# A change to a kernel

A Trainium2 kernel in raw Bass. Each change is traced through the code before it is run; then its result is given, and at the end why.

## The inputs

From the reference program:

~~~python
D_MODEL = 1024
BATCH = 1
SEQ = 1024
DEPTH = 1
D_MIX = D_MODEL
D_CONV = D_MIX // 2
CONV_GROUPS = 8
D_GLA = D_MIX - D_CONV
GLA_HEADS = 4
HEAD_V = D_GLA // GLA_HEADS
HEAD_K = HEAD_V // 2
D_GLA_K = GLA_HEADS * HEAD_K
GATE_RANK = 16
GATE_NORMALIZER = 16.0
CHUNK = 64
D_FF = 2816
CONV_WIDTH = 3
EPS = 1e-6
SPLIT_SIZES = (D_CONV, D_CONV, D_CONV,
               D_GLA_K, D_GLA_K, D_GLA, D_GLA,
               GATE_RANK, GATE_RANK)
D_IN = sum(SPLIT_SIZES)
N_MIXERS = 2
RMS_EPS = 1e-6
MLA_HEADS = 8
QK_NOPE_DIM = 128
QK_ROPE_DIM = 64
V_HEAD_DIM = 128
Q_LORA_RANK = 384
KV_LORA_RANK = 256
ROPE_THETA = 10000.0
Q_BLOCK = 128
MLA_WIDTH = MLA_HEADS * V_HEAD_DIM
MLA_QK_DIM = QK_NOPE_DIM + QK_ROPE_DIM
MLA_IN_WIDTH = Q_LORA_RANK + KV_LORA_RANK + QK_ROPE_DIM + MLA_WIDTH
HYENA_WIDTH = D_MODEL
HYENA_ORDER = 2
SHORT_CONV = 3
POS_EMB_DIM = 33
POS_BANDS = (POS_EMB_DIM - 1) // 2
FILTER_HIDDEN = 64
N_DIRS = 2
DECAY_TARGET = 1e-2
FAST_DECAY_PCT = 0.3
def setup_inputs(seed=0):
    out = dict(first_inputs(seed))
    for name, value in second_inputs(seed + 1).items():
        if name != "x":
            out[name + "_2"] = value
    return out
def setup_inputs(seed=0):
    import zlib
    import numpy as np
    out = dict(_drawn_inputs(seed))
    spreads = {}
    factors = {'gate_bias_fwd': 4.613,
     'gate_bias_bwd': 4.299,
     'l0_norm_2': 8.0,
     'l0_q_norm_2': 8.0,
     'l0_kv_norm_2': 8.0,
     'final_norm_2': 5.9}
    for name, (base, spread) in spreads.items():
        noise = np.random.default_rng([zlib.crc32(name.encode()), seed]).standard_normal(out[name].shape)
        drawn = base * np.exp(spread * noise) if base else spread * noise
        out[name] = jnp.asarray(drawn.astype(out[name].dtype))
    for name, factor in factors.items():
        out[name] = (out[name] * factor).astype(out[name].dtype)
    return out
~~~

## The kernel

This version passes the check below. Parts that the changes do not touch are left out, as marked.

~~~python
from contextlib import ExitStack
import concourse.bass as bass
from concourse import mybir
ACT = mybir.ActivationFunctionType
ALU = mybir.AluOpType
AX = mybir.AxisListType
F32 = mybir.dt.float32
F32R = mybir.dt.float32r
U8 = mybir.dt.uint8
P = 128
T = 1024
HT = 512
D = 1024
KT = D // P
TT = T // P
FF = 2816
FT = FF // P
HEADS = 4
CH = 64
NCH = T // CH
DMA = 16
EPS = 1e-6
MH = 8
ROPE = 64
QR, KVR = 384, 256
QT, KVT = QR // P, KVR // P
CT = QT + KVT
SOFT = (P + ROPE) ** -0.5
RING = 3
STG = 2
# ... lines 31 to 37 stand in the diff
U_L0 = U_DOWN + 2 * FT
U_ATT = U_L0 + 14
U_LAST = U_ATT + 12
NU = U_LAST + 8
DEEP = 5
BY_ACT = (*range(U_OUT + 2, U_L0 + 5),)
KINDS = ("P1", "P2", "P6", "P5", "P7", "P4", "P3")
SW_ORDER = [(q + back, kind) for q in range(SP, FT + 1)
            for back, kind in ((0, "P1"), (-1, "P4"), (0, "P2"), (-1, "P3"), (0, "P6"), (0, "P5"), (0, "P7"))
            if SP <= q + back < FT]
SW_TAKEN = [(q + back, part) for q in range(SP, FT + 1) for back, part in ((-1, "C22"), (-1, "C12"), (0, "C11"))
            if SP <= q + back < FT]
SW_MADE = ("T1", "T3", "B11", "B21", "T4", "T2", "B22")
SW_RIGHT = {"P1": "B11", "P2": "B21", "P3": "B22", "P4": "T4", "P5": "T1", "P6": "T2", "P7": "T3"}
L0_SLOTS = (0, 1, 2, 3, 0, 1, 2, 3, 0, 1, 2, 3, 0, 1)
E_CONV = U_CONV
E_OUT = U_OUT
E_L0 = E_OUT + 2 * KT
E_LAST = E_L0 + 14
GLA_AT = {0: "scores0", 2: "scores1", 4: "keys", 6: "values", 10: "sums", 21: "output", 23: "norm"}
C_PRE, C_POST, C_FPRE, C_FPOST, C_L0, C_FIN = (KT * n for n in range(6))
C_CN = 6 * KT
C_HN = C_CN + CT
C_BIAS = C_HN + 1
C_CA = C_BIAS + HEADS
C_CF = C_CA + 12
NC = C_CF + 6 * FT
LINE_PAD = 88
def block_kernel(nc, xT, w_units, cols, w_gate, cos_t, sin_t, ident_t, mask_t, outT):
    ctx = ExitStack()
    with ctx:
        def sem(name):
            return ctx.enter_context(nc.semaphore(name))
        def sb(name, shape, dt=F32):
            return ctx.enter_context(nc.sbuf_tensor(name, shape, dt))
        def over(*tensors):
            with ExitStack() as s:
                return [s.enter_context(nc.sbuf_tensor(*t)) for t in tensors]
        mix = nc.dram_tensor("mix", (12 * P, T), F32, kind="Internal").ap()
        resid1 = nc.dram_tensor("resid1", (KT, P, T), F32, kind="Internal").ap()
        resid2 = nc.dram_tensor("resid2", (KT, P, T), F32, kind="Internal").ap()
        acts = nc.dram_tensor("acts", (FT, P, T), F32, kind="Internal").ap()
        gates = nc.dram_tensor("gates", (MH, P, T), F32, kind="Internal").ap()
        heads = nc.dram_tensor("heads", (MH, P, T), F32, kind="Internal").ap()
        col = sb("col", [P, NC])
        idn = sb("idn", [P, P])
        ones = sb("ones", [P, P])
        epsc = sb("epsc", [P, 2])
        mask = sb("mask", [P, 2, HT], U8)
        stat = sb("stat", [P, 4, 4])
        dec = sb("dec", [P, 2, NCH])
        sb("to_line", [P, LINE_PAD])
        wstage = sb("wstage", [P, STG, 8, P])
        wh = sb("wh", [P, RING, 8, P], F32R)
        wl = sb("wl", [P, RING, 8, P], F32R)
        rstd = sb("rstd", [P, T])
        root = sb("root", [P, T])
        sq = sb("sq", [P, 2, T])
        xin, = over(("xin", [P, KT, T], F32))
        ko, vt, ki, kq, gc, qi, conv, prod = over(
            ("ko", [P, T], F32), ("vt", [P, T], F32), ("ki", [P, T], F32), ("kq", [P, T], F32),
            ("gc", [P, T], F32), ("qi", [P, T], F32), ("conv", [P, T], F32), ("prod", [P, T], F32))
        yo, = over(("yo", [P, KT, T], F32))
        yoh, = over(("yoh", [P, KT, T], F32R))
        _f, sw3 = over(("pad12", [P, 6, T], F32), ("sw3", [P, 8, P], F32R))
        ch, gspill = over(("ch", [P, CT, T], F32R), ("gspill", [P, 3, T], F32))
        _c, qnh, qnl, qps = over(("pad2", [P, CT, T], F32), ("qnh", [P, 2, HT], F32R),
                                 ("qnl", [P, 2, HT], F32R), ("qps", [P, 2, HT], F32R))
        sb("region1", [P, 8 * T])
        hh, hl = over(("hh", [P, KT, T], F32R), ("hl", [P, KT, T], F32R))
        hhf, hlf = over(("hhf", [P, KT, T], F32), ("hlf", [P, KT, T], F32))
        ybh, ybl = over(("ybh", [P, 4, T], F32R), ("ybl", [P, 4, T], F32R))
        _e, wy = over(("pad9", [P, 8, T], F32), ("wy", [P, 8, 8, P], F32R))
        pth, ptl, vh, vl, pp = over(
            ("pth", [P, TT, HT], F32R), ("ptl", [P, TT, HT], F32R), ("vh", [P, TT, 2 * P], F32R),
            ("vl", [P, TT, 2 * P], F32R), ("pp", [P, 4, T], F32))
        y3, res = over(("y3", [P, KT, T], F32), ("res", [P, KT, T], F32))
        sb("region2", [P, 16 * T])
        yah, yal, cum, m01, lr, wg = over(
            ("yah", [P, 4, T], F32R), ("yal", [P, 4, T], F32R), ("cum", [P, HEADS, T], F32),
            ("m01", [P, T], F32), ("lr", [32, T], F32), ("wg", [32, HEADS, P], F32))
        spill, _y, sgo, _z, spv, scf, scb = over(
            ("spill", [P, 3, T], F32), ("pad3", [P, 4, T], F32), ("sgo", [P, T], F32), ("pad4", [P, HEADS, T], F32),
            ("spv", [P, NCH, P], F32), ("scf", [P, HT], F32), ("scb", [P, HT], F32))
        _w, xr = over(("pad5", [P, 12, T], F32), ("xr", [P, 2, T], F32))
        uu, t3h, t3l, t4l, t1h, t1l, cc = over(
            ("uu", [P, 2, T], F32), ("t3h", [P, 4, HT], F32R), ("t3l", [P, 4, HT], F32R), ("t4l", [P, 4, HT], F32R),
            ("t1h", [P, 4, HT], F32R), ("t1l", [P, 4, HT], F32R), ("cc", [P, 3, T], F32))
        _g, t3f, t4f, _h, t1f = over(("pad13", [P, 4, T], F32), ("t3f", [P, 4, HT], F32), ("t4f", [P, 4, HT], F32),
                                     ("pad14", [P, 2, T], F32), ("t1f", [P, 4, HT], F32))
        _x, wx = over(("pad8", [P, 8, T], F32), ("wx", [P, 4, 8, P], F32R))
        kph, kpl, cost, sint, cl, cq, acc = over(
            ("kph", [P, T], F32R), ("kpl", [P, T], F32R), ("cost", [P, T], F32), ("sint", [P, T], F32),
            ("cl", [P, CT, T], F32R), ("cq", [P, CT, T], F32), ("acc", [P, T], F32))
        _a, _b, knh, knl, rope, qpb = over(
            ("pad6", [P, 4, T], F32), ("pad7", [P, CT, T], F32), ("knh", [P, 2, T], F32R),
            ("knl", [P, 2, T], F32R), ("rope", [P, 2, HT], F32), ("qpb", [P, 2, HT], F32R))
        sb("region3", [P, 15 * T])
        psum = ctx.enter_context(nc.psum_tensor("psum", [P, 8, HT], F32))
        kot, vv, sc = ko, vt, sq[:, 1, :]
        def bank(n):
            return psum[:, n, :]
        def slot(n):
            return psum[:, 2 * n:2 * n + 2, :].rearrange("p a b -> p (a b)")
        def in_slot(n):
            return wh[:, n], wl[:, n]
        EXTRA = ((wx[:, 0], wx[:, 1]), (wx[:, 2], wx[:, 3]))
        DEEP_PLACES = (EXTRA[0], EXTRA[1], in_slot(1), in_slot(2), in_slot(0))
        OUT_PLACES = (in_slot(1), in_slot(2), in_slot(0), *((wy[:, 2 * j], wy[:, 2 * j + 1]) for j in range(4)),
                      in_slot(1), in_slot(2), in_slot(0), EXTRA[0], EXTRA[1], in_slot(1), in_slot(2), in_slot(0),
                      EXTRA[0], EXTRA[1], in_slot(1), in_slot(2), in_slot(0), EXTRA[0])
        def half_slot(n, part):
            return tuple(w[:, n % RING, 4 * part:4 * part + 4] for w in (wh, wl))
        SW_PLACES = {"P1": half_slot(2 * SP - 1, 0), "P2": half_slot(2 * SP - 1, 1),
                     "P6": half_slot(2 * SP, 0), "P5": half_slot(2 * SP, 1),
                     "P7": half_slot(2 * SP + 1, 0), "P4": half_slot(2 * SP + 1, 1), "P3": (sw3[:, 0:4], sw3[:, 4:8])}
        T0, T1 = slice(0, HT), slice(HT, T)
        SW_HIGH = {"B11": hh[:, 0:4, T0], "B21": hh[:, 4:8, T0], "B22": hh[:, 4:8, T1], "T2": hh[:, 0:4, T1],
                   "T1": t1h[:, :, :], "T3": t3h[:, :, :], "T4": yoh[:, 0:4, T0]}
        SW_LOW = {"B11": hl[:, 0:4, T0], "B21": hl[:, 4:8, T0], "B22": hl[:, 4:8, T1], "T2": hl[:, 0:4, T1],
                  "T1": t1l[:, :, :], "T3": t3l[:, :, :], "T4": t4l[:, :, :]}
        SW_FULL = {"B11": yo[:, 0:4, T0], "B21": yo[:, 4:8, T0], "B22": yo[:, 4:8, T1], "T2": yo[:, 0:4, T1],
                   "T1": t1f[:, :, :], "T3": t3f[:, :, :], "T4": t4f[:, :, :]}
        sums_of = {kind: sq[:, n // 2, n % 2 * HT:n % 2 * HT + HT].rearrange("p (k m) -> p k m", k=4)
                   for n, kind in enumerate(("P5", "P6", "P7", "P3"))}
        a_tiles = [(hh, hhf, k) for k in range(4)] + [(hl, hlf, k) for k in range(4)] \
            + [(hh, hhf, k) for k in range(4, 8)] + [(hl, hlf, k) for k in range(4, 7)]
        ain = [f[:, k, T1] for _w, f, k in a_tiles[0::3]]
        ah = [r[:, k, T1] for r, _f, k in a_tiles[1::3]]
        al = [r[:, k, T1] for r, _f, k in a_tiles[2::3]]
        def product_unit(q, kind):
            return U_SW + 7 * (q - SP) + KINDS.index(kind)
        def product_done(q, kind):
            return U_SW + SW_ORDER.index((q, kind)) + 1
        def taken_after(q, part):
            return 2 * SP + SW_TAKEN.index((q, part)) + 1
        def snapped_after(q, n):
            return 3 * (q - SP) + n + 1
        def snap_place(q, n):
            return (root[:, T0], (root[:, T1], rstd[:, T0])[(q - SP) % 2], rstd[:, T1])[n]
        def made(name, piece):
            return 2 * SW_MADE.index(name) + piece + 1
        def loads(u):
            return u if u < U_SW else u - 5 * NS
        def stage(u):
            return wstage[:, loads(u) % STG]
        def staged(u):
            return w_loaded[loads(u) % STG], DMA * (loads(u) // STG + 1)
        def pair_stage(q, s):
            return wstage[:, (U_SW + s) % STG]
        def pair_staged(q, s):
            n = U_SW + 2 * (q - SP) + s
            return w_loaded[n % STG], DMA * (n // STG + 1)
        def product_source(q, kind):
            if kind in sums_of:
# ... lines 193 to 199 stand in the diff
            if u < U_FF + 5:
                return OUT_PLACES[u - U_OUT]
            if u < U_SW:
                return in_slot((u - U_FF + 2) % RING)
            if u < U_DOWN:
                return SW_PLACES[KINDS[(u - U_SW) % 7]]
            if u < U_L0 + 4:
                return DEEP_PLACES[(u - U_DOWN) % DEEP]
            return in_slot(ring(u))
        def place_free(u):
            if u < RING:
                return None
            if U_OUT + 3 <= u < U_OUT + 7:
                return U_OUT
            if u == U_OUT + 7:
                return U_OUT + 1
            if u in (U_OUT + 8, U_OUT + 9):
                return u - 6
            if u in (U_OUT + 10, U_OUT + 11):
                return U_OUT + 1
            if U_OUT + 12 <= u < U_FF + 5:
                return u - DEEP + 1
            if U_FF + 5 <= u < U_FF + 8:
                return u - 3
            if U_SW <= u < U_DOWN:
                q, kind = SP + (u - U_SW) // 7, KINDS[(u - U_SW) % 7]
                if q > SP:
# ... lines 227 to 233 stand in the diff
                return U_L0 + (3 if u == U_L0 + 5 else 4)
            return u - RING + 1
        def dram_unit(u):
            return u if u < U_OUT + KT else u - KT if u < U_SW else u - KT - 5 * NS - (FT if u >= U_DOWN + FT else 0)
        def halves_before(n, half):
            return 2 * KT * (n - 1) + KT * half
        def head_parts(k):
            if k < CT:
                return ch[:, k, :], cl[:, k, :]
            if k < CT + 2:
                return knh[:, k - CT, :], knl[:, k - CT, :]
            return kph[:, :], kpl[:, :]
        def chunk_kv(c):
            q = c // 2
            return bank(4 + 2 * (c % 2) + q // 4)[:, q % 4 * P:q % 4 * P + P]
        w_loaded = [sem(f"w_loaded{i}") for i in range(STG)]
        w_high, w_split, w_act = sem("w_high"), sem("w_split"), sem("w_act")
        unit_done = sem("unit_done")
        col_in, const_in, tile_in = sem("col_in"), sem("const_in"), [sem(f"tile_in{k}") for k in range(KT)]
        ones_set, m01_set, pad_set = sem("ones_set"), sem("m01_set"), sem("pad_set")
        mask_set = sem("mask_set")
        h_hi, h_lo, sq_ready, sq_used = sem("h_hi"), sem("h_lo"), sem("sq_ready"), sem("sq_used")
        root_ready, rstd_ready, evac = sem("root_ready"), sem("rstd_ready"), sem("evac")
        go_silu, spilled = sem("go_silu"), [sem(f"spilled{j}") for j in range(3)]
        gate_done, gate_fn, la_ready, cum_ready = sem("gate_done"), sem("gate_fn"), sem("la_ready"), sem("cum_ready")
        prod_ready, conv_mid, conv_sum = sem("prod_ready"), sem("conv_mid"), sem("conv_sum")
        ya_hi, ya_lo = sem("ya_hi"), sem("ya_lo")
        q_in, k_in, v_in, g_in = sem("q_in"), sem("k_in"), sem("v_in"), [sem("g_in0"), sem("g_in1")]
        gate_evac = sem("gate_evac")
        exp_q, exp_k, to_last, exp_last = sem("exp_q"), sem("exp_k"), sem("to_last"), sem("exp_last")
        qi_ready, ki_ready, to_first = sem("qi_ready"), sem("ki_ready"), sem("to_first")
        kout_ready = sem("kout_ready")
        kt_done, vt_done, kot_ready, vv_ready = sem("kt_done"), sem("vt_done"), sem("kot_ready"), sem("vv_ready")
        kv_done, state_step, sc_done, sc_masked = sem("kv_done"), sem("state_step"), sem("sc_done"), sem("sc_masked")
        sc_ready, o_done, osq_ready, osum_done = sem("sc_ready"), sem("o_done"), sem("osq_ready"), sem("osum_done")
        oroot, o_norm, yb_hi, yb_lo = sem("oroot"), sem("o_norm"), sem("yb_hi"), sem("yb_lo")
        yb_last = sem("yb_last")
        acc_step, half_sum, half_root, half_rstd = sem("acc_step"), sem("half_sum"), sem("half_root"), sem("half_rstd")
        half_tile, norm_sum = sem("half_tile"), sem("norm_sum")
        xr_in = [[sem(f"xr_in{k}{half}") for half in range(2)] for k in range(2)]
        res_scaled, res_ready, res_out = sem("res_scaled"), sem("res_ready"), sem("res_out")
        sw_sum, sw_hi, sw_lo, sw_snap = sem("sw_sum"), sem("sw_hi"), sem("sw_lo"), sem("sw_snap")
        w_sum, val_taken, halves_done = sem("w_sum"), sem("val_taken"), sem("halves_done")
        up_evac, tap_sum, act_silu, a_mul = sem("up_evac"), sem("tap_sum"), sem("act_silu"), sem("a_mul")
        act_out = [sem(f"act_out{j}") for j in range(2)]
        a_hi, a_lo, down_done = sem("a_hi"), sem("a_lo"), sem("down_done")
        y_even, y_odd = sem("y_even"), sem("y_odd")
        rope_in, rope_part, kp_sum, kp_hi, kp_lo = sem("rope_in"), sem("rope_part"), sem("kp_sum"), sem("kp_hi"), sem("kp_lo")
        csq_ready, cacc_step, csum_done, c_root, c_rstd = sem("csq_ready"), sem("cacc_step"), sem("csum_done"), sem("c_root"), sem("c_rstd")
        c_norm, c_hi, c_lo = sem("c_norm"), sem("c_hi"), sem("c_lo")
        gate_silu, gate_out = sem("gate_silu"), [sem(f"gate_out{j}") for j in range(3)]
        piece_done, piece_hi, piece_out = sem("piece_done"), sem("piece_hi"), sem("piece_out")
        qp_part, qp_sum, qp_hi, qp_lo = sem("qp_part"), sem("qp_sum"), sem("qp_hi"), sem("qp_lo")
        s_done, s_max, s_bias, s_exp = sem("s_done"), sem("s_max"), sem("s_bias"), sem("s_exp")
        s_inv, p_ready, t_done, pt_hi, pt_lo = sem("s_inv"), sem("p_ready"), sem("t_done"), sem("pt_hi"), sem("pt_lo")
        pv_done, og_ready = sem("pv_done"), sem("og_ready")
        gate_in, head_out = [sem(f"gate_in{g}") for g in range(2)], [sem(f"head_out{g}") for g in range(2)]
        o_in, oh_ready, ol_ready = [sem("o_in0"), sem("o_in1")], sem("oh_ready"), sem("ol_ready")
        half_done, y_scaled = sem("half_done"), sem("y_scaled")
        def residual_in(m):
            return tile_in[m], DMA * (2 + sum(i % DEEP == m for i in range(2 * FT)))
        fin_half, out_half = sem("fin_half"), sem("out_half")
        fsq_ready, facc_step, fin_ready, out_done = sem("fsq_ready"), sem("facc_step"), sem("fin_ready"), sem("out_done")
        block = ctx.enter_context(nc.Block())
        def wait(eng, s, v):
            if not isinstance(v, int) or v > 0:
                eng.wait_ge(s, v)
        PIECES = (
            ((1, 0, "N1", 6), (2, 0, "R1", 7), (2, 1, "V0", 7), (3, 0, "V1", 6), (3, 1, "K0", 7), (4, 0, "V2", 6),
             (4, 1, "K1", 7), (5, 0, "V3", 6), (5, 1, "N0", 7)),
            ((1, 0, "N1", 6), (3, 0, "K0", 6), (4, 0, "K1", 7), (5, 0, "N0", 6), (6, 0, "R0", 7)))
        AHEAD = ("K0", "K1", "N0", "R0")
        FIRST = ("R0", "N0", "K0", "K1")
        PAIR = len(PIECES[0]) + len(PIECES[1])
        def pieces(pair, par, step, place, last):
            base, found = pair * PAIR + (len(AHEAD) + len(PIECES[0]) * par), []
            for j, (at, where, kind, bk) in enumerate(PIECES[par]):
                if (at, where) == (step, place) and not (last and par and kind in AHEAD):
                    before = max((k + 1 for k in range(j) if PIECES[par][k][3] == bk), default=bk - 7)
                    found.append((base + j, kind, bk, base + before))
# ... lines 314 to 320 left out
        def _(sync):
# ... lines 322 to 329 left out
            def load_pair(q):
                sync.wait_ge(w_split, U_SW if q == SP else product_unit(q - 1, "P4") + 1)
# ... lines 332 to 387 left out
            def load_activation(i):
# ... lines 389 to 394 left out
                else:
                    sync.wait_ge(unit_done, product_done(FT - 1, "P6") if i < 3 else U_DOWN)
# ... lines 397 to 407 left out
            for i in range(2 * FT):
                load_activation(i)
                load_unit(U_DOWN + i)
                if FT + 9 <= i < FT + 9 + KT:
                    move_residual(2, 0, i - FT - 9, resid1, resid2)
            for u in range(U_L0, U_L0 + 7):
# ... lines 414 to 416 left out
            for u in range(U_L0 + 7, NU):
# ... lines 418 to 423 left out
        def _(pool):
# ... lines 425 to 434 left out
            def split_one(u):
                high, low = place(u)
# ... lines 437 to 445 left out
                pool.tensor_tensor(low, stage(u), high.bitcast(F32), ALU.subtract).then_inc(w_split, 1)
# ... lines 447 to 501 left out
            pool.wait_ge(w_split, U_DOWN)
            for u in range(U_DOWN, U_L0 + 4):
                split_one(u)
            pool.wait_ge(half_root, 4)
            split_one(U_L0 + 4)
            pool.wait_ge(h_lo, 5 * KT)
            for u in range(U_L0 + 5, NU):
# ... lines 509 to 514 left out
        def _(pe):
# ... lines 516 to 573 left out
            for u in range(2, U_CONV):
# ... lines 575 to 577 left out
                unit(slot(u % 3), u % RING, H)
# ... lines 579 to 642 left out
            for c in range(12):
                for k in range(KT):
# ... lines 645 to 650 left out
                    mm = products(slot((c + 1) % 2), (U_CONV + c) % RING, k, H, k, k == 0, k == KT - 1)
# ... lines 652 to 656 left out
            def out_half(half, m, ks):
                t = slice(half * HT, half * HT + HT)
                high, low = place(U_OUT + half * KT + m)
# ... lines 660 to 664 left out
                for k in ks:
# ... lines 666 to 668 left out
                    for n, (w, x) in enumerate(((high, xh), (high, xl), (low, xh))):
# ... lines 670 to 718 left out
            def ff_unit(j, count):
                pe.wait_ge(w_split, count + (U_FF + 1))
                pe.wait_ge(up_evac, count - 3)
                unit(slot(j % 4), (j + 2) % RING, H)
# ... lines 723 to 742 left out
            def product(q, kind):
# ... lines 744 to 747 left out
                elif kind == "P2":
                    pe.wait_ge(up_evac, taken_after(q - 2, "C11") if q >= SP + 2 else 2 * q - 3)
                elif kind == "P5":
# ... lines 751 to 753 left out
                else:
                    pe.wait_ge(sw_snap, snapped_after(q, ("P6", "P7", "P4").index(kind)))
                out = bank(second if kind == "P2" else third if kind in ("P5", "P3") else first)
                high, low = SW_PLACES[kind]
                xh, xl = SW_HIGH[SW_RIGHT[kind]], SW_LOW[SW_RIGHT[kind]]
                for k in range(4):
                    if q == SP and k % 2 == 0:
                        pe.wait_ge(sw_lo, made(SW_RIGHT[kind], k // 2))
                    for n, (w, x) in enumerate(((high, xh), (high, xl), (low, xh))):
                        mm = pe.matmul(out, w[:, k, :], x[:, k, :], start=kind in ("P1", "P2", "P5") and k == n == 0,
# ... lines 764 to 767 left out
            def down(half, k, tiles):
                i = half * FT + k
                high, low = DEEP_PLACES[i % DEEP]
                for m in tiles:
                    for n, (w, x) in enumerate(((high, ah), (high, al), (low, ah))):
# ... lines 773 to 778 left out
            for half in range(2):
                for k in range(FT):
                    pe.wait_ge(w_split, U_DOWN + half * FT + k + 1)
# ... lines 782 to 802 left out
            next_layer(2, U_L0, [place(U_L0 + j) for j in range(4)],
                       lambda bk: (y_odd, 4 + bk // 2 + 1) if bk % 2 else (y_even, 4 + bk // 2 + 1), (0, 5), 1,
                       ((acc_step, 12 + 12), (fsq_ready, 2 * KT)))
            fifth_unit(U_L0, 5, (evac, E_L0 + 1))
            for j in range(5, len(L0_SLOTS)):
                pe.wait_ge(w_split, U_L0 + j + 1)
# ... lines 809 to 811 left out
                unit(slot(L0_SLOTS[j]), ring(U_L0 + j), H)
# ... lines 813 to 960 left out
        def _(act):
# ... lines 962 to 1137 left out
            high_tiles(6, 7)
            out_tile(1, 5)
            weight_high(U_FF + 1)
            out_tile(1, 6)
            weight_high(U_FF + 2)
            weight_high(U_FF + 3)
            out_tile(1, 7)
            norm_root(1, 0, 3)
            half_roots(1, 7, 2)
            weight_high(U_FF + 4)
            for k in range(KT):
                residual_tile(1, 1, k, C_FPRE)
            norm_root(1, 1, 0)
            weight_high(U_FF + 5)
            def ff_centre(p, s, counted):
                tap = C_CF + 6 * p + 3 * s + 1
                if s and p >= 2:
                    act.wait_ge(act_out[p % 2], DMA * (p // 2))
                if not s:
                    wait(act, a_mul, p)
                act.activation((cc[:, 0, :], cc[:, 1 + p % 2, :])[s], uu[:, 1 - s, :], ACT.Copy,
                               scale=col[:, tap:tap + 1]).then_inc(conv_mid, 1)
            def old_centre(p, s):
                act.wait_ge(up_evac, 2 * p + s + 1)
                if p == 0 and s == 0:
                    act.wait_ge(half_tile, 1)
                ff_centre(p, s, 0)
            def ff_silu(p):
                act.wait_ge(tap_sum, p * 4 + (2 if p < SP else 4))
                act.activation(cc[:, 0, :], cc[:, 0, :], ACT.Silu).then_inc(act_silu, 1)
            def ff_store(p):
                act.wait_ge(a_mul, p + 1)
                act.dma_start(acts[p], cc[:, 1 + p % 2, :]).then_inc(act_out[p % 2], DMA)
            def down_parts(i, weight_last=False):
                if not weight_last:
                    weight_high(U_DOWN + i)
                act.wait_ge(tile_in[i % DEEP], DMA * (i // DEEP + 2))
                act.wait_ge(unit_done, U_DOWN + i - DEEP + 1 if i >= DEEP else
                            product_done(FT - 1, "P6") if i < 3 else U_DOWN)
                act.activation(ah[i % DEEP], ain[i % DEEP], ACT.Copy).then_inc(a_hi, 1)
                if weight_last:
                    weight_high(U_DOWN + i)
            def right_high(name, after, *free):
                act.wait_ge(sw_sum, after)
                for f in free:
                    act.wait_ge(*f)
                for piece in range(2):
                    k = slice(2 * piece, 2 * piece + 2)
                    act.activation(SW_HIGH[name][:, k, :], SW_FULL[name][:, k, :], ACT.Copy).then_inc(sw_hi, 1)
            def product_high(q, kind):
                u = product_unit(q, kind)
                if kind in sums_of:
                    act.wait_ge(w_sum, 4 * (q - SP) + ("P5", "P6", "P7", "P3").index(kind) + 1)
                else:
                    act.wait_ge(*pair_staged(q, kind == "P4"))
                act.wait_ge(unit_done, place_free(u))
                if (q, kind) == (SP, "P3"):
                    act.wait_ge(sw_lo, 2 * len(SW_MADE))
                act.activation(place(u)[0], product_source(q, kind), ACT.Copy).then_inc(w_act, 1)
            def snap(q, n):
                act.wait_ge(unit_done, product_done(q, ("P1", "P6", "P7")[n]))
                if n == 1 and q >= SP + 2:
                    act.wait_ge(up_evac, taken_after(q - 2, "C12"))
                elif n != 1 and q > SP:
                    act.wait_ge(up_evac, taken_after(q - 1, ("C11", None, "C22")[n]))
                elif n:
                    act.wait_ge(up_evac, 2 * SP)
                act.activation(snap_place(q, n), bank(4 * (q % 2)), ACT.Copy).then_inc(sw_snap, 1)
            def value_taken(q):
                act.wait_ge(unit_done, product_done(q, "P4"))
                act.wait_ge(tap_sum, (q - 1) * 4 + (4 if q == SP else 2))
                act.activation(uu[:, 0, T0], bank(4 * (q % 2)), ACT.Copy).then_inc(val_taken, 1)
            def sw_centre(q, s):
                if s:
                    act.wait_ge(val_taken, q - SP + 1)
                act.wait_ge(up_evac, taken_after(q, "C22" if s else "C12"))
                ff_centre(q, s, 0)
            weight_high(U_FF + 6)
            weight_high(U_FF + 7)
            for p in range(SP - 1):
# ... lines 1218 to 1226 stand in the diff
                if p >= 2:
                    weight_high(U_FF + 2 * p + 5) if p < SP - 2 else product_high(SP, "P2")
                ff_store(p)
            right_high("B11", KT, (halves_done, 1))
            right_high("B21", KT)
            right_high("T4", KT + 4, (sw_lo, made("B11", 1)))
            old_centre(SP - 1, 0)
            product_high(SP, "P6")
            product_high(SP, "P5")
            right_high("T2", KT + 3, (unit_done, U_SW))
            product_high(SP, "P7")
            product_high(SP, "P4")
            snap(SP, 0)
            old_centre(SP - 1, 1)
            right_high("B22", KT)
            snap(SP, 1)
            product_high(SP, "P3")
            product_high(SP + 1, "P1")
            product_high(SP + 1, "P2")
            ff_silu(SP - 1)
            for q in range(SP + 1, FT):
                snap(q - 1, 2)
                product_high(q, "P6")
                product_high(q, "P5")
                snap(q, 0)
                product_high(q, "P7")
                ff_store(q - 2)
                value_taken(q - 1)
                sw_centre(q - 1, 1)
                product_high(q, "P4")
                product_high(q, "P3")
                sw_centre(q - 1, 0)
                snap(q, 1)
                if q + 1 < FT:
                    product_high(q + 1, "P1")
                    product_high(q + 1, "P2")
                ff_silu(q - 1)
            snap(FT - 1, 2)
            down_parts(0)
            ff_store(FT - 2)
            value_taken(FT - 1)
            sw_centre(FT - 1, 1)
            down_parts(1)
            sw_centre(FT - 1, 0)
            down_parts(2)
            ff_silu(FT - 1)
            down_parts(3)
            ff_store(FT - 1)
            down_parts(4)
            def down_tiles(half):
                t = slice(half * HT, half * HT + HT)
                def taken(m):
                    act.wait_ge(*((down_done, half * (KT - 1) + m + 1)))
                    act.activation(yo[:, m, t], bank(m), ACT.Copy).then_inc(y_even, 1)
                def squared(m):
                    if m % 2:
                        act.wait_ge(y_odd, half * 4 + m // 2 + 1)
                    else:
                        act.wait_ge(y_even, half * 4 + m // 2 + 1)
                    if m >= 3:
                        act.wait_ge(acc_step, 12 + half * 6 + m - 2)
                    act.activation(sq[:, m % 2, t] if m else root[:, t], yo[:, m, t], ACT.Square).then_inc(fsq_ready, 1)
                for m in range(0, KT, 2):
                    taken(m)
                    if half and m < 6:
                        squared(m // 2)
                for m in range(3 if half else 0, KT):
                    squared(m)
            for i in range(DEEP, 2 * DEEP):
                down_parts(i)
            act.wait_ge(res_out, 2 * KT * DMA)
            for j in range(2):
                act.wait_ge(act_out[j], FT // 2 * DMA)
            first_residuals(resid1)
            for i in range(2 * DEEP, FT + 4):
                down_parts(i)
            down_tiles(0)
            down_parts(FT + 4)
            half_roots(0, KT - 1, 3)
            for i in range(FT + 5, FT + 8):
# ... lines 1307 to 1312 left out
            for j in range(4):
                weight_high(U_L0 + j)
            down_tiles(1)
            norm_root(2, 0, 1)
            weight_high(U_L0 + 4)
            half_roots(1, 7, 4)
            act.wait_ge(unit_done, U_L0)
# ... lines 1320 to 1481 left out
        def _(dve):
# ... lines 1483 to 1628 left out
            def residual_tile(n, half, k, post, gain):
                t = slice(half * HT, half * HT + HT)
                before = halves_before(n, half)
                low = lambda k: low_of(yo[:, k, t], gain, k, t, KT + before + k + 1)
# ... lines 1633 to 1636 left out
                if k:
                    low(k - 1)
# ... lines 1639 to 1646 left out
                if k == KT - 1:
                    low(k)
# ... lines 1649 to 1659 left out
            out_added(1, 1)
            low_tiles(2, 3)
            out_added(1, 2)
            low_tiles(4, 5)
            out_added(1, 3)
            low_tiles(6, 7)
            for m in range(4, KT - 1):
                out_added(1, m)
            norm_inverse(1, 0)
            half_inverse(1, 2)
            for k in range(KT):
                residual_tile(1, 1, k, C_POST, C_FPRE)
            def half_scaled(out, half, signal):
                t = slice(half * HT, half * HT + HT)
                dve.tensor_tensor(out[:, t], bank(half), rstd[:, t], ALU.mult).then_inc(signal, 1)
            dve.wait_ge(half_done, 1)
            half_scaled(uu[:, 1, :], 0, half_tile)
            norm_inverse(1, 1)
            dve.wait_ge(rstd_ready, 3)
            dve.wait_ge(res_out, 2 * KT * DMA)
            def ff_parts(p):
                return cc[:, 0, :], cc[:, 1 + p % 2, :]
            def projected(p, s):
                dve.wait_ge(unit_done, U_FF + 2 * p + s + 1)
                if p or s:
                    scaled(uu[:, 1 - s, :], slot((2 * p + s) % 4), up_evac)
                else:
                    half_scaled(uu[:, 1, :], 1, up_evac)
            def taps(p, s, nth):
                tap = lambda n: col[:, p * 6 + (C_CF + 3 * s + n):p * 6 + (C_CF + 3 * s + n + 1)]
                part = ff_parts(p)[s]
                dve.wait_ge(conv_mid, HEADS + 2 * p + nth + 1)
                for n in (0, 2):
                    if n:
                        dve.wait_ge(tap_sum, p * 4 + 2 * nth + 1)
                    to, of = (slice(1, T), slice(0, T - 1)) if n == 0 else (slice(0, T - 1), slice(1, T))
                    dve.scalar_tensor_tensor(part[:, to], uu[:, 1 - s, of], tap(n), part[:, to], ALU.mult,
                                             ALU.add).then_inc(tap_sum, 1)
            def gated_unit(p):
                part = ff_parts(p)
                dve.wait_ge(tap_sum, p * 4 + 4)
                dve.wait_ge(act_silu, p + 1)
                dve.tensor_tensor(part[1], part[1], part[0], ALU.mult).then_inc(a_mul, 1)
            def normalised(*tiles):
                for k in tiles:
                    dve.scalar_tensor_tensor(yo[:, k, :], yo[:, k, :], col[:, C_FPRE + k:C_FPRE + k + 1], rstd[:, :],
                                             ALU.mult, ALU.mult).then_inc(sw_sum, 1)
            def right_sum(out, a, b, after):
                dve.wait_ge(sw_sum, after)
                dve.tensor_tensor(out, a, b, ALU.subtract).then_inc(sw_sum, 1)
            def right_low(name, *pieces):
                for piece in pieces:
                    k = slice(2 * piece, 2 * piece + 2)
                    dve.wait_ge(sw_hi, made(name, piece))
                    dve.tensor_tensor(SW_LOW[name][:, k, :], SW_FULL[name][:, k, :], f32(SW_HIGH[name][:, k, :]),
                                      ALU.subtract).then_inc(sw_lo, 1)
            def product_low(q, kind):
                u = product_unit(q, kind)
                dve.wait_ge(w_act, BY_ACT.index(u) + 1)
                dve.tensor_tensor(place(u)[1], product_source(q, kind), f32(place(u)[0]), ALU.subtract).then_inc(w_split, 1)
            def left_sums(q):
                a, b = pair_stage(q, 0), pair_stage(q, 1)
                dve.wait_ge(*pair_staged(q, 0))
                dve.wait_ge(*pair_staged(q, 1))
                dve.tensor_tensor(sums_of["P5"], b[:, 0:4], b[:, 4:8], ALU.add).then_inc(w_sum, 1)
                dve.wait_ge(w_sum, 4 * (q - SP) + 1)
                dve.tensor_tensor(sums_of["P6"], sums_of["P5"], a[:, 0:4], ALU.subtract).then_inc(w_sum, 1)
                dve.tensor_tensor(sums_of["P7"], a[:, 0:4], b[:, 0:4], ALU.subtract).then_inc(w_sum, 1)
                dve.wait_ge(w_sum, 4 * (q - SP) + 2)
                dve.tensor_tensor(sums_of["P3"], a[:, 4:8], sums_of["P6"], ALU.subtract).then_inc(w_sum, 1)
            def taken_part(q, part):
                n, product, t, s = {"C11": (1, "P2", T0, 0), "C22": (2, "P5", T1, 1), "C12": (2, "P3", T1, 0)}[part]
                with_snap = {"C11": 0, "C22": 2, "C12": 1}[part]
                dve.wait_ge(unit_done, product_done(q, product))
                dve.wait_ge(sw_snap, snapped_after(q, with_snap))
                dve.wait_ge(tap_sum, (q - 1) * 4 + (4 if s == (q == SP) else 2))
                dve.tensor_tensor(uu[:, 1 - s, t], bank(4 * (q % 2) + n), snap_place(q, with_snap),
                                  ALU.add).then_inc(up_evac, 1)
            def a_low(i):
                dve.wait_ge(a_hi, i + 1)
# ... lines 1740 to 1746 stand in the diff
                    right_sum(b["T1"], b["T2"], b["B11"], KT)
                elif job == "T3":
                    right_sum(b["T3"], b["B22"], b["T2"], KT)
                elif job == "T2":
                    right_sum(b["T2"], b["B22"], b["T1"], KT + 2)
                elif job == "T4":
                    right_sum(b["T4"], b["B21"], b["T2"], KT + 3)
                elif job in ("T1 low", "T3 low"):
                    right_low(job[0:2], 0, 1)
                else:
                    normalised(*job)
            for p in range(SP - 1):
                projected(p, 0)
                if p == 0:
                    projected(0, 1)
                if p < len(LATER):
                    later(LATER[p][0])
                taps(p, 0, 0)
                if p:
                    projected(p, 1)
                if p < len(LATER):
                    later(LATER[p][1])
                taps(p, 1, 1)
                gated_unit(p)
            dve.wait_ge(w_split, U_SW)
            product_low(SP, "P1")
            product_low(SP, "P2")
            left_sums(SP)
            right_low("B11", 0, 1)
            right_low("B21", 0, 1)
            right_low("T4", 0, 1)
            projected(SP - 1, 0)
            product_low(SP, "P6")
            product_low(SP, "P5")
            right_low("T2", 0, 1)
            product_low(SP, "P7")
            product_low(SP, "P4")
            projected(SP - 1, 1)
            taps(SP - 1, 0, 0)
            taken_part(SP, "C11")
            right_low("B22", 0, 1)
            product_low(SP, "P3")
            product_low(SP + 1, "P1")
            product_low(SP + 1, "P2")
            taps(SP - 1, 1, 1)
            left_sums(SP + 1)
            gated_unit(SP - 1)
            for q in range(SP + 1, FT):
                taken_part(q - 1, "C22")
                for kind in ("P6", "P5", "P7"):
                    product_low(q, kind)
                taps(q - 1, 1, 0)
                product_low(q, "P4")
                taken_part(q - 1, "C12")
                product_low(q, "P3")
                taps(q - 1, 0, 1)
                taken_part(q, "C11")
                if q + 1 < FT:
                    product_low(q + 1, "P1")
                    product_low(q + 1, "P2")
                gated_unit(q - 1)
                if q + 1 < FT:
                    left_sums(q + 1)
            taken_part(FT - 1, "C22")
            a_low(0)
            taps(FT - 1, 1, 0)
            a_low(1)
            taken_part(FT - 1, "C12")
            taps(FT - 1, 0, 1)
            a_low(2)
            gated_unit(FT - 1)
            a_low(3)
            def down_tiles(half):
                t = slice(half * HT, half * HT + HT)
                def taken(m):
                    dve.wait_ge(*((down_done, half * (KT - 1) + m + 1) if m < KT - 1 else (unit_done, U_DOWN + (1 + half) * FT)))
                    dve.tensor_copy(yo[:, m, t], bank(m)).then_inc(y_odd, 1)
                def added(m):
                    dve.wait_ge(fsq_ready, half * KT + m + 1)
                    if m > 1:
# ... lines 1827 to 1862 left out
            dve.wait_ge(unit_done, U_L0 + 1)
# ... lines 1864 to 1866 left out
            dve.wait_ge(unit_done, U_L0 + 2)
# ... lines 1868 to 1872 left out
            for n in range(CT):
                if n:
                    dve.wait_ge(unit_done, U_L0 + n + 2)
# ... lines 1876 to 1883 left out
            def gate_tile(m):
                dve.wait_ge(unit_done, U_L0 + 7 + m)
# ... lines 1886 to 1907 left out
            def low(dst, src, high_, count, wait, signal):
# ... lines 1909 to 1918 left out
            def one_low(q, half, high, highs, lows):
                dve.wait_ge(qp_hi, high)
                for a, b in zip(highs, lows):
                    low = dve.tensor_tensor(q[b:b + 32, half, :], rope[a:a + 32, 0, :], f32(q[a:a + 32, half, :]),
                                            ALU.subtract)
                low.then_inc(qp_lo, 1)
            def second_low(pair, half):
                one_low(qpb, half, pair * 4 + (2 * half + 2), (32, 96), (0, 64))
            def piece(number, kind, bk, out_before, pair, par):
# ... lines 1928 to 1939 left out
                low(out, bank(bk), high, plain(number, pair, par, kind), piece_hi, piece_out)
# ... lines 1941 to 1957 left out
            def turned(pair, par, n):
                q = slice(n % 4 * P, n % 4 * P + P)
                low(ptl[:, :, q], slot(2).rearrange("p (k q) -> p k q", k=TT), pth[:, :, q],
# ... lines 1961 to 1989 left out
            def head_low(k):
                low(head_parts(k)[1], sq[:, k % 2, :], head_parts(k)[0], k + 1, oh_ready, ol_ready)
# ... lines 1992 to 2005 left out
            for g in range(2):
# ... lines 2007 to 2009 left out
                low(head_parts(7)[1][:, t], root[:, t], head_parts(7)[0][:, t], MH + g, oh_ready, ol_ready)
# ... lines 2011 to 2121 left out
~~~

## The check

Each version is built for the chip and then run in the instruction-level simulator with its race detector on. The run must end, and the outputs must be finite and agree with the reference within bounds. A version can fail by a data race, a semaphore race, a deadlock, NaN or inf, wrong values, a read of memory that it has not written, or a refusal by the build. The simulator fills memory that was never written with NaN and refuses most reads of bytes that still belong to an earlier tile.

## Change 1, to the kernel above

~~~diff
--- before.py
+++ after.py
@@ -31,7 +31,7 @@
 U_CONV = 13
 U_OUT = 25
 U_FF = U_OUT + 16
-SP = 7
+SP = 5
 NS = FT - SP
 U_SW = U_FF + 2 * SP
 U_DOWN = U_SW + 7 * NS
@@ -193,7 +193,7 @@
                 return sums_of[kind]
             return pair_stage(q, kind == "P4")[:, 4 * (kind != "P1"):4 * (kind != "P1") + 4]
         def ring(u):
-            return (u + 1) % RING
+            return (u - U_L0 + 1) % RING
         def place(u):
             if u < U_OUT:
                 return in_slot(u % RING)
@@ -227,7 +227,7 @@
                     return product_done(q - 1, kind)
                 return U_SW - 2 if kind in ("P1", "P2") else U_SW - 1 if kind in ("P6", "P5") else U_SW
             if U_DOWN <= u < U_DOWN + DEEP:
-                return product_done(FT - 1, ("P5", "P5", "P2", "P5", "P4")[u - U_DOWN])
+                return product_done(FT - 1, ("P5", "P5", "P5", "P4", "P2")[u - U_DOWN])
             if U_DOWN <= u < U_L0 + 5:
                 return u - DEEP + 1
             if u in (U_L0 + 5, U_L0 + 6):
@@ -1218,9 +1218,9 @@
                 old_centre(p, 0)
                 if p >= 2:
                     weight_high(U_FF + 2 * p + 4) if p < SP - 2 else product_high(SP, "P1")
-                if p == 3:
+                if p == 1:
                     right_high("T1", KT + 1, (unit_done, U_FF + 5))
-                if p == 4:
+                if p == 2:
                     right_high("T3", KT + 2)
                 ff_silu(p)
                 old_centre(p, 1)
@@ -1740,7 +1740,7 @@
                 dve.wait_ge(unit_done, U_DOWN + i - DEEP + 1 if i >= DEEP else
                             product_done(FT - 1, "P6") if i < 2 else U_DOWN)
                 dve.tensor_tensor(al[i % DEEP], ain[i % DEEP], f32(ah[i % DEEP]), ALU.subtract).then_inc(a_lo, 1)
-            LATER = (((0, 1), (2, 3)), ((4, 5), (6, 7)), ("T1", "T3"), ("T2", "T1 low"), ("T4", "T3 low"))
+            LATER = (((0, 1, 2, 3), (4, 5, 6, 7)), ("T1", "T3"), ("T2", "T1 low"), ("T4", "T3 low"))
             def later(job):
                 b = SW_FULL
                 if job == "T1":
~~~

### Trace

1. Hunks in order.
- `SP` 7→5: NS 15→17, U_SW 55→51, U_DOWN 160→170, U_L0 204→214. It moves `SW_PLACES`, every unit number from `U_SW` on and the loop bounds.
- `ring(u)` becomes relative to U_L0; it picks the wh/wl slot.
- `place_free` for the first five down units: new tuple P5,P5,P5,P4,P2.
- ACT: T1 high moves to p==1, T3 high to p==2 (t1h, t3h, `sw_hi`).
- DVE: `LATER` has four entries, with four tiles per job at p=0 (yo, `sw_sum`).

2. Do the weight slots hand over correctly into the seven-product part? `half_slot(2 * SP - 1, …)` gives 9%3=0 for P1/P2, 10%3=1 for P6/P5, 11%3=2 for P7/P4. Plain units use `in_slot((u - U_FF + 2) % RING)`: unit U_SW-3 (j=7) is in slot 0, j=8 in slot 1, j=9 in slot 2. The returns `U_SW - 2`, `U_SW - 1`, `U_SW` are the completion counts of those three, so each half is freed in time.

3. And out again? DEEP_PLACES = EXTRA0, EXTRA1, slots 1, 2, 0. Slot 1 held P6/P5, and the last is P5. Slot 2 held P7/P4, last P4. Slot 0 held P1/P2, last P2. The tuple reads P5, P4, P2 for them. EXTRA0/1 are region3 8T..12T, the same bytes as t1h/t1l, which P5 reads (`"P5": "T1"`), so P5 frees them.

4. Can the later wait on P4 lock? ACT reaches `down_parts(3)` after `snap(FT - 1, 2)`, the snap P4 waits for, and after `value_taken(FT - 1)`, which already waited for P4. No cycle.

5. Ring after the down part: 44 units, so U_L0+0 is DEEP index 4 (slot 0), +3 is slot 1, and U_L0-1 is index 3 (slot 2). ring(U_L0+4)=5%3=2, freed by `u - DEEP + 1` = U_L0. ring(+5)=0, last used by U_L0+0, and the wait is U_L0+3. ring(+6)=1, last used by +3, and the wait is U_L0+4. The old formula would have given 215%3=2 for U_L0 itself, against 1 before; the new one keeps the old mapping, since 204%3=0. Uses of the slot formula in omitted lines cannot be checked.

6. Staging: U_SW is odd in both, and `pair_stage` and `pair_staged` agree. loads(U_DOWN)=170-85=85, against 160-75=85; loads(U_L0)=129 in both. `dram_unit` is consistent: the pair of q lies where plain units 2q, 2q+1 would lie, with eight k tiles each.

7. PSUM: the last plain units j=8,9 use slots 0,1, as 12,13 did modulo 4. SP stays odd, so P1 of q=5 uses bank 4. P2 of q=5 waits `up_evac` 2q-3=7, which is j=6 of slot 2 evacuated; q=6 waits 9, j=8 of slot 0. The last q-SP is 16 instead of 14, both even, so the snap place at the end is the same.

8. ACT loop, p=0..3. Highs +6,+7 come before it, p=2 makes U_FF+8 and +9, p=3 makes P1, P2. That is ten plain units, none missing, and the `BY_ACT` count follows unit order. The high of U_FF+8 waits U_FF+6, and PE unit 5 needs only `up_evac` 2: met. P1 waits for the pair load, which needs w_split U_SW; unit U_FF+9 was made at p=2.

9. T1 earlier: is its memory free? At p=1 DVE first waits `unit_done` U_FF+3 in `projected(1, 0)`, then writes t1f (10T..12T), used by unit U_FF in EXTRA1: done. T1 high writes 8T..10T, EXTRA0 of U_FF+4, and waits `(unit_done, U_FF + 5)`. That unit needs `up_evac` 1, already given, so ACT at p=1 does not hang. It also waits `sw_sum` 9, which DVE gives before `taps(1, 0, 0)`.

10. DVE order: sw_sum 1..8 at p=0, T1=9 and T3=10 at p=1, T2=11 at p=2, T4=12 at p=3. T2 overwrites B12 only after waiting KT+2=10, so T1 and T3 have read it. T1 low at p=2 waits sw_hi 1,2 (ACT p=1); T3 low at p=3 waits 3,4 (ACT p=2, needing sw_sum 10). T1 low overwrites t1f after T2 read it. The sw_hi order stays T1,T3,B11,B21,T4,T2,B22, as in `SW_MADE`.

11. Does normalising tiles 2..7 earlier in yo hit a reader? Before the loop DVE passes `residual_tile(1, 1, k…)` for all k, with its lows, and the waits on `rstd_ready` 3 and `res_out` 2*KT*DMA. rstd is still whole: `snap(SP, 2)` waits behind later work, with n=0 going to root and n=2 after `up_evac` 2*SP or beyond. It holds.

12. Two more tile pairs by seven products change rounding only slightly. Stores keep parity, `act_out[p % 2]`. Omitted PE loops for the plain units are not judged.

13. Weighing: no printed count disagrees. The riskiest new access is T1 high over EXTRA0 at p==1, closed by `(unit_done, U_FF + 5)`; next is slot 2 reused at U_DOWN+3, closed by "P4". The remaining risk is a slot or count fixed in omitted lines. The forecast is a pass.

Verdict before the run: it passes the check (chance of passing: 88 in 100).

### Result

The version passed the check.

## Why change 1 passed

A near version failed with a data race:

~~~text
RaceCondition: Single-core race (core 0)
WRITE(wh) without proper synchronization with prior op READ(wh) which is PE instruction #4868, but this WRITE is only synchronized with PE instructions through #4866.
Prior Instruction I-6578 :  PE Matmult out=[dt.float32@psum_set:[[4096, 128], [1, 512]]] in=[dt.float32r@hl_set:[[8192, 128], [1, 512]], dt.float32r@wh_set:[[3072, 128], [1, 128]]] start_tensor_calc=False stop_tensor_calc=False tile_size=(128, 128) tile_position=(0, 0) 
[cut]
~~~

From that version to this one:

~~~diff
--- before.py
+++ after.py
@@ -194,5 +194,5 @@
             return pair_stage(q, kind == "P4")[:, 4 * (kind != "P1"):4 * (kind != "P1") + 4]
         def ring(u):
-            return (u + 1) % RING
+            return (u - U_L0 + 1) % RING
         def place(u):
             if u < U_OUT:
~~~

The weak place is where the down part hands `wh`/`wl` to the L0 units. Now U_DOWN = 170 and U_L0 = 214, so U_L0 has deep index 44 % 5 = 4, `in_slot(0)`, and U_L0-1 has index 3, `in_slot(2)`. For U_L0+4, `place_free` gives `u - DEEP + 1` = U_L0. That covers only units up to U_L0-1, so slot 2 is the one free. `return (u - U_L0 + 1) % RING` gives 5 % 3 = 2.

The near version has `(u + 1) % RING` = 219 % 3 = 0, the slot that unit U_L0 still reads. U_L0+5 would then take 220 % 3 = 1, held by U_L0+3, after a wait of only U_L0+3.

Its message fits: a write of `wh` is ordered only through PE #4866, while matmul #4868 reads `wh` with `hl`. The unit and slot are not named, so U_L0+4 over U_L0 is likely. In the kernel before the change, U_L0 = 204 is a multiple of 3, so both formulas agree.

The deciding rule comes from the code: a slot may be rewritten only after `unit_done` passes its last reader.

On a chip. No chip run of this version is shown, and a pass in the simulator leaves that open.

The trace in hindsight. The forecast was right. Step 5 decided it: ring(U_L0+4) = 2, freed by U_L0; +5 takes slot 0 after U_L0+3, and +6 takes slot 1 after U_L0+4. Recounted, these hold, as does 215 % 3 = 2 against 205 % 3 = 1. Step 5 did not follow the old formula to the clash at U_L0+4. Steps 5 and 12 rested on left-out lines (other uses of the slot formula, the PE loops); the pass settles both doubts for the simulator only.

To carry over. When a change shifts unit numbers, recompute each modulo-based slot at the hand-over between two placement schemes, and compare its last reader with the count that the free rule waits for.
